# A change to a kernel

A Trainium2 kernel in raw Bass. Each change is traced through the code before it is run; then its result is given, and at the end why.

## The inputs

From the reference program:

~~~python
D_MODEL = 1024
BATCH = 1
SEQ = 256
DEPTH = 1
EPS = 1e-6
ROPE_THETA = 500000.0
Q_BLOCK = 128
MLA_HEADS = 8
MLA_Q_LORA = 256
MLA_KV_LORA = 128
MLA_NOPE = 64
MLA_ROPE = 32
MLA_V = 64
DSA_HEADS = 8
DSA_HEAD_DIM = 64
DSA_ROT = DSA_HEAD_DIM // 4
IDX_HEADS = 8
IDX_DIM = 64
IDX_ROT = IDX_DIM // 4
TOPK_MAX = 256
N_EXPERTS = 32
TOP_K = 4
D_FF = 1024
SWIGLU_LIMIT = 7.0
SWIGLU_ALPHA = 1.702
EXPERT_BLOCK = 256
IN_SPLITS = (MLA_Q_LORA, MLA_KV_LORA, MLA_ROPE,
             DSA_HEADS * DSA_HEAD_DIM, DSA_HEAD_DIM, DSA_HEAD_DIM,
             IDX_HEADS * IDX_DIM, IDX_DIM, IDX_HEADS,
             D_MODEL, D_MODEL)
D_IN = 256 + 128 + 32 + 512 + 64 + 64 + 512 + 64 + 8 + D_MODEL + D_MODEL
kernel_name = 'hybrid_mla_dsa_gated_moe_block'
_drawn_inputs = setup_inputs
def setup_inputs(seed: int = 0) -> dict:
    key = jax.random.key(seed)
    ks = jax.random.split(key, 20)
    f32 = jnp.float32
    L = DEPTH
    def nrm(k, shape, scale):
        return jax.random.normal(k, shape, f32) * scale
    def gain(k, shape):
        return 1.0 + 0.1 * jax.random.normal(k, shape, f32)
    return {
        'x': nrm(ks[0], (BATCH, SEQ, D_MODEL), 1.0),
        'positions': jnp.tile(jnp.arange(SEQ, dtype=jnp.int32)[None, :], (BATCH, 1)),
        'attn_norm_g': gain(ks[1], (L, D_MODEL)),
        'w_in': nrm(ks[2], (L, D_MODEL, D_IN), D_MODEL ** -0.5),
        'mla_q_norm_g': gain(ks[3], (L, MLA_Q_LORA)),
        'mla_w_uq': nrm(ks[4], (L, MLA_Q_LORA, MLA_HEADS * (MLA_NOPE + MLA_ROPE)), MLA_Q_LORA ** -0.5),
        'mla_kv_norm_g': gain(ks[5], (L, MLA_KV_LORA)),
        'mla_w_ukv': nrm(ks[6], (L, MLA_KV_LORA, MLA_HEADS * (MLA_NOPE + MLA_V)), MLA_KV_LORA ** -0.5),
        'w_branch_mla': nrm(ks[7], (L, MLA_HEADS * MLA_V, D_MODEL), (MLA_HEADS * MLA_V) ** -0.5),
        'w_branch_dsa': nrm(ks[8], (L, DSA_HEADS * DSA_HEAD_DIM, D_MODEL), (DSA_HEADS * DSA_HEAD_DIM) ** -0.5),
        'w_out': nrm(ks[9], (L, D_MODEL, D_MODEL), D_MODEL ** -0.5),
        'ffn_norm_g': gain(ks[10], (L, D_MODEL)),
        'router_w': nrm(ks[11], (L, D_MODEL, N_EXPERTS), D_MODEL ** -0.5),
        'router_b': nrm(ks[12], (L, N_EXPERTS), 0.01),
        'w_gate_up': nrm(ks[13], (L, N_EXPERTS, D_MODEL, 2 * D_FF), D_MODEL ** -0.5),
        'b_gate_up': nrm(ks[14], (L, N_EXPERTS, 2 * D_FF), 0.02),
        'w_down': nrm(ks[15], (L, N_EXPERTS, D_FF, D_MODEL), D_FF ** -0.5),
        'b_down': nrm(ks[16], (L, N_EXPERTS, D_MODEL), 0.02),
        'final_norm_g': gain(ks[17], (D_MODEL,)),
    }
def setup_inputs(seed=0):
    import zlib
    import numpy as np
    out = dict(_drawn_inputs(seed))
    spreads = {}
    factors = {'b_gate_up': 5.161, 'b_down': 5.973}
    for name, (base, spread) in spreads.items():
        noise = np.random.default_rng([zlib.crc32(name.encode()), seed]).standard_normal(out[name].shape)
        drawn = base * np.exp(spread * noise) if base else spread * noise
        out[name] = __import__('jax').numpy.asarray(drawn.astype(out[name].dtype))
    for name, factor in factors.items():
        out[name] = (out[name] * factor).astype(out[name].dtype)
    return out
~~~

## The kernel

This version passes the check below. Parts that the changes do not touch are left out, as marked.

~~~python
from contextlib import ExitStack
import numpy as np
import concourse.bass as bass
from concourse import mybir
ALU = mybir.AluOpType
ACT = mybir.ActivationFunctionType
AXX = mybir.AxisListType.X
F32 = mybir.dt.float32
F32R = mybir.dt.float32r
I32 = mybir.dt.int32
P = 128
TOKENS, D = 256, 1024
TT = TOKENS // P
EPS = 1e-6
# ... lines 15 to 19 left out
Q_LORA, KV_LORA, NOPE, ROPE, V_DIM = 256, 128, 64, 32, 64
QK = NOPE + ROPE
HD, ROT = 64, 16
# ... lines 23 to 29 left out
EXPERTS, EXP_K, FF = 32, 4, 1024
LIMIT, ALPHA = 7.0, 1.702
SLOTS = 64
CHUNKS = TOKENS // SLOTS
TABLE = EXPERTS * (CHUNKS + 1)
KC = D // P
BLK = 512
UNIT = KC * BLK
HALF = BLK // 2
RING = 6
FRONT_UNITS = 13
GU_UNITS, DN_UNITS = 4, 2
UNITS = GU_UNITS + DN_UNITS
SLOTS_W = 2 * UNITS
PARTS = {7: 2, 8: 2, 9: 4, 10: 4, 11: 4}
ORDER = (6, 7, 1, 8, 2, 3, 4, 9, 10, 5, 0, 11)
# ... lines 46 to 72 left out
def build(nc, x, positions, attn_norm_g, w_in, mla_q_norm_g, mla_w_uq, mla_kv_norm_g, mla_w_ukv,
# ... lines 74 to 77 left out
    with ctx:
        def sb(name, shape, dt=F32, scope=ctx):
            return scope.enter_context(nc.sbuf_tensor(name, shape, dt))
        def sem(name):
            return ctx.enter_context(nc.semaphore(name))
        cst = sb("cst", [P, KEPT])
        xs = sb("x_res", [P, TT, D])
        bias_gu = sb("bias_gu", [P, EXPERTS, 16])
        stat = sb("stat", [P, 16])
# ... lines 87 to 155 left out
        raw = sb("raw", [P, SLOTS_W, UNIT])
        gub = sb("gub", [P, 2, BLK])
        xT = sb("xT", [P, 4, 2, SLOTS])
        ev = sb("ev", [P, BLK])
# ... lines 160 to 164 left out
        scat = gated[:, :, :].rearrange("p t n -> p (t n)")
        final_g = raw[:, ORDER[0], 0:D]
        B = [ctx.enter_context(nc.psum_tensor(f"bank{i}", [P, BLK], F32)) for i in range(8)]
        ZB, TB, SB, VB = B[0:2], B[2:4], B[4:6], B[6:8]
        TURN = TB + SB
        IDX_BANKS = (SB, TB, SB)
        ACC, GU, PREP, DN = B[0:4], B[4:6], B[6], B[7]
        def const(name, rows=P):
# ... lines 173 to 188 left out
        part_in = {k: [sem(f"part_in{k}_{c}") for c in range(n - 1)] for k, n in PARTS.items()}
        raw_in = [sem(f"raw_in{i}") for i in range(SLOTS_W)]
        out_done = sem("out_done")
# ... lines 192 to 278 left out
        used = sem("used")
# ... lines 280 to 284 left out
        glu_ok = sem("glu_ok")
        lin_ok = sem("lin_ok")
        sig2_ok = sem("sig2_ok")
        prod_ok = sem("prod_ok")
        act_ok = sem("act_ok")
        dn_ev = sem("dn_ev")
        scat_ps = sem("scat_ps")
        sums_ok = sem("sums_ok")
        x1_in = sem("x1_in")
        yg_ok = sem("yg_ok")
        y_sq = sem("y_sq")
        y_ms = sem("y_ms")
# ... lines 297 to 303 stand in the diff
        w_uq_v = mla_w_uq[0].rearrange("(p c) n -> p c n", c=2)
        w_ukv_v = mla_w_ukv[0]
        w_br_v = [w[0].rearrange("(c p) n -> p c n", p=P) for w in (w_branch_mla, w_branch_dsa)]
# ... lines 307 to 312 stand in the diff
            return unit(n)[:, 0:KC * cols].rearrange("p (c n) -> p c n", c=KC)
        U_UP, U_G, U_BR, U_WO = 4, 5, 9, 11
        up_q = unit(U_UP)[:, 0:2 * HEADS * QK].rearrange("p (c n) -> p c n", c=2)
        up_kv = unit(U_UP)[:, 2 * HEADS * QK:2 * HEADS * QK + HEADS * (NOPE + V_DIM)]
        br_w = [unit(U_BR + i)[:, 0:4 * D].rearrange("p (c n) -> p c n", c=4) for i in range(2)]
        EXTRA = [16 if s in (1, U_UP % RING) else 0 for s in range(RING)]
        def landed_front(eng, n):
            eng.wait_ge(raw_in[n % RING], 16 * (n // RING + 1) + EXTRA[n % RING])
        def used_up(eng, n):
            if n < U_UP:
                eng.wait_ge(z_ps, 2 * n + 2)
# ... lines 324 to 327 left out
            elif n < U_WO:
                eng.wait_ge(br_ps, KC)
            else:
                eng.wait_ge(wo_ps, 3 + n - U_WO)
        FRONT_LOADS = [len([n for n in range(FRONT_UNITS) if n % RING == s]) for s in range(SLOTS_W)]
        def arrived(slot):
            return 16 * FRONT_LOADS[slot] + (EXTRA[slot] if slot < RING else 0)
        def landed_expert(eng, j, place):
            slot = ORDER[place % SLOTS_W]
            eng.wait_ge(raw_in[slot], 16 * j + (16 * (place // SLOTS_W + 1) + arrived(slot)))
            return raw[:, slot, :]
        def landed_part(eng, j, place, c):
            each = 4 // PARTS.get(place, 1)
            if c % each == 0 and c // each < PARTS.get(place, 1) - 1:
                eng.wait_ge(part_in[place][c // each], 16)
            elif c % each == 0:
                landed_expert(eng, j, place)
        def units_through_gate_up(i):
            if isinstance(i, int) and i == 0:
                return GU_UNITS
            return UNITS * i + (GU_UNITS - DN_UNITS)
        def units_through_down(i):
            return UNITS * i + (UNITS + GU_UNITS)
# ... lines 351 to 360 left out
        def _(sp):
            sp.dma_start(xs[:, 0, :], x[0, 0:P, :]).then_inc(x_in[0], 16)
            def load_front(n):
                if n >= RING:
                    used_up(sp, n - RING)
                done = raw_in[n % RING]
                if n == 0:
                    c0, w = Z_UNITS[0][0]
                    for cs, landed in zip(Z_FIRST, (*z_part, done)):
                        sp.dma_start(unit3(0, w)[:, cs, :], w_in_v[:, cs, c0:c0 + w]).then_inc(landed, 16)
                elif n == 1:
                    at = 0
                    for c0, w in Z_UNITS[1]:
                        sp.dma_start(unit3(1, 200)[:, :, at:at + w], w_in_v[:, :, c0:c0 + w]).then_inc(done, 16)
                        at += w
                elif n < 4:
                    c0, w = Z_UNITS[n][0]
                    sp.dma_start(unit3(n, w), w_in_v[:, :, c0:c0 + w]).then_inc(done, 16)
                elif n == U_UP:
                    sp.dma_start(up_kv, w_ukv_v).then_inc(done, 16)
                    sp.dma_start(up_q, w_uq_v).then_inc(done, 16)
                elif n < U_BR:
                    c0 = GATES_AT + (n - U_G) * BLK
                    sp.dma_start(unit3(n), w_in_v[:, :, c0:c0 + BLK]).then_inc(done, 16)
                elif n < U_WO:
                    sp.dma_start(br_w[n - U_BR], w_br_v[n - U_BR]).then_inc(done, 16)
                else:
                    c0 = (n - U_WO) * BLK
                    sp.dma_start(unit3(n), w_out_v[:, :, c0:c0 + BLK]).then_inc(done, 16)
            def load_gate_up(e, u, slot):
                sp.dma_start(raw[:, slot, :], w_gu_v[e, u // 2, :, u % 2 * UNIT:(u % 2 + 1) * UNIT]).then_inc(raw_in[slot], 16)
            def load_down(e, u, slot):
                sp.dma_start(raw[:, slot, :], w_dn_v[e, u]).then_inc(raw_in[slot], 16)
            load_front(0)
            sp.dma_start(xs[:, 1, :], x[0, P:2 * P, :]).then_inc(x_in[1], 16)
# ... lines 396 to 409 left out
            load_gate_up(0, 0, ORDER[0])
            sp.wait_ge(s_mx, 7)
            sp.wait_ge(pv_ps, 6)
            load_gate_up(0, 1, ORDER[1])
            used_up(sp, 7)
            load_gate_up(0, 2, ORDER[2])
            sp.wait_ge(s_mx, 12)
            load_gate_up(0, 3, ORDER[3])
            used_up(sp, 8)
            load_gate_up(1, 0, ORDER[4])
            sp.dma_start(rw[:, :, :], router_w[0].rearrange("(c p) n -> p c n", p=P)).then_inc(router_in, 16)
            for c in range(KC):
                sp.dma_start(g_ffn[:, c:c + 1], ffn_norm_g[0, c * P:(c + 1) * P].rearrange("(p a) -> p a", a=1)).then_inc(router_in, 16)
            used_up(sp, 9)
            load_gate_up(1, 1, ORDER[5])
            used_up(sp, 10)
            load_gate_up(1, 2, ORDER[6])
            load_gate_up(1, 3, ORDER[7])
            sp.wait_ge(br_ok, 2 * KC)
            load_down(0, 0, ORDER[8])
            used_up(sp, 11)
            load_down(0, 1, ORDER[9])
            used_up(sp, 12)
            load_gate_up(2, 0, ORDER[10])
            sp.wait_ge(lg_ps, 2)
            load_gate_up(2, 1, ORDER[11])
            def load_round(j, last):
                even = sp.snap((2 * j) % EXPERTS)
                odd = sp.snap((2 * j + 1) % EXPERTS)
                even_last = sp.snap((2 * j + (EXPERTS - 1)) % EXPERTS)
                even_next = sp.snap((2 * j + 2) % EXPERTS)
# ... lines 441 to 446 stand in the diff
                    for c in range(n):
                        at = slice(c * UNIT // n, (c + 1) * UNIT // n)
                        done = part_in[k][c] if c < n - 1 else raw_in[ORDER[k]]
                        sp.dma_start(raw[:, ORDER[k], at], src(at)).then_inc(done, 16)
                load(0, load_gate_up, even, 2)
                load(1, load_gate_up, even, 3)
                for u in range(DN_UNITS):
                    load(2 + u, load_down, even_last, u)
                if last:
                    for u in range(GU_UNITS):
# ... lines 457 to 464 stand in the diff
                    for u in range(DN_UNITS):
                        load(8 + u, load_down, even, u)
                    for u in range(DN_UNITS):
                        load(10 + u, load_gate_up, even_next, u)
            sp.wait_ge(n_ok, 1)
            pairs = sp.value_load(n_items[0:1, 1:2], min_val=EXPERTS // 2 - 2, max_val=EXPERTS * CHUNKS // 2 - 2) + 2
            with sp.Fori(1, pairs - 1) as j:
                load_round(j, False)
            load_round(pairs - 1, True)
            sp.wait_ge(used, SLOTS_W * pairs + (1 - SLOTS_W))
# ... lines 475 to 486 stand in the diff
            def gemm(o, lhs, rhs, n, start=True):
                for c in range(n):
                    mm = pe.matmul(o, lhs(c), rhs(c), start=start and c == 0, stop=c == n - 1)
                return mm
            def turned(o, src):
                return pe.transpose(o, src, ident)
            def open_clock(n):
                for _ in range(n):
                    pe.matmul(B[6][:, 0:P], work[:, 0, 0:P], work[:, 0, 0:P], start=True, stop=True)
            pe.wait_ge(warm_ok, 1)
            open_clock(5)
            pe.wait_ge(cst_in, 16)
            def turn_x(t):
                pe.wait_ge(x_in[t], 16)
                for c in range(KC):
                    tr = turned(B[2 + 2 * t + c // 4][:, (c % 4) * P:(c % 4 + 1) * P], xs[:, t, c:D:KC])
                    if c % 4 == 3:
                        tr.then_inc(hT_ps, 1)
            def spread_rstd():
                pe.wait_ge(diag_ok, TT)
                pe.wait_ge(rest_in, 16)
                for t in range(TT):
                    mm = pe.matmul(B[6][:, t * P:(t + 1) * P], const("ones"), diag[:, t, :], start=True, stop=True)
                mm.then_inc(rstd_ps, 1)
            z_n = 0
            def z_unit(n):
                nonlocal z_n
                w = sum(c for _, c in Z_UNITS[n])
                for t in range(TT):
# ... lines 516 to 523 left out
                    for c in range(KC):
# ... lines 525 to 532 left out
                        mm = pe.matmul(ZB[t][:, 0:w], hT[:, c, t * P:(t + 1) * P], unit3(n, w)[:, c, :],
                                       start=c == 0, stop=c == KC - 1)
                    mm.then_inc(z_ps, 1)
                    z_n += 1
            def scores(b):
                t, heads = BATCHES[b]
                w = P * (t + 1)
                for m, h in enumerate(heads):
                    mm = pe.matmul(SB[b % 2][:, m * w:(m + 1) * w], qmT[:, h, t * P:(t + 1) * P], kmT[:, h, 0:w],
                                   start=True, stop=True)
                mm.then_inc(s_ps, 1)
            def pair_scores(b, banks, signal):
                t = PAIR_BATCHES[b][0]
                w, n = P * (t + 1), len(PAIR_BATCHES[b][1])
                for m in range(n):
                    for k in range(2):
                        h = PAIR_BATCHES[b + k][1][m]
                        rows = slice(HD * k, HD * k + HD)
                        mm = pe.matmul(banks[k][:, m * w:(m + 1) * w], qT[rows, h // 2, t * P:(t + 1) * P], kT[rows, 0:w],
                                       start=True, stop=True)
                        if m == n - 1:
                            mm.then_inc(signal, 1)
# ... lines 555 to 565 left out
            def gate_block():
# ... lines 567 to 575 left out
                mm = gemm(ZB[g_n % 2][:, 0:TOKENS], lambda c: unit3(n)[:, c, a:a + P], lambda c: hT[:, c, :], KC)
                mm.then_inc(g_ps, 1)
# ... lines 578 to 619 left out
            for t in range(TT):
                at = slice(t * P, (t + 1) * P)
# ... lines 622 to 624 left out
                gemm(SB[1][:, 0:256], lambda c: c_qT[:, c, at], lambda c: up_q[:, c, BLK:768], 2).then_inc(up_ps, 1)
# ... lines 626 to 628 left out
                for j in range(2):
                    mm = gemm(VB[j][:, :], lambda c: c_kvT[:, at], lambda c: up_kv[:, j * BLK:(j + 1) * BLK], 1)
                mm.then_inc(up_ps, 1)
# ... lines 632 to 655 left out
            def turn_probs(b):
# ... lines 657 to 659 left out
                for m in range(4):
                    at = (m % 2) * 2 + m // 2 if b >= 8 else m
                    tr = turned(TB[b % 2][:, at * P:(at + 1) * P], prob[:, b % 2, m * P:(m + 1) * P])
                tr.then_inc(pT_ps, 1)
            def values(b):
                t, heads = BATCHES[b]
                pe.wait_ge(pT_ok, b + 1)
                for kt in range(t + 1):
                    for n, h in enumerate(heads):
                        m = n * (t + 1) + kt
                        half = V_DIM * (h % 2)
                        mm = pe.matmul(VB[t][half:half + V_DIM, (h // 2) * P:(h // 2 + 1) * P], v_ml[:, kt, h, :],
                                       probT[:, b % 2, m * P:(m + 1) * P], start=kt == 0, stop=kt == t)
                mm.then_inc(pv_ps, 1)
            def pair_values(b):
# ... lines 675 to 678 left out
                at = (heads[0] // 2) * P
                for kt in range(t + 1):
                    for k in range(2):
                        mm = pe.matmul(VB[t][V_DIM * k:V_DIM * (k + 1), at:at + n], z_kv[:, kt, HD:2 * HD],
                                       probT[:, (b + k) % 2, kt * n:(kt + 1) * n], start=kt == 0, stop=kt == t)
                        if kt == t:
                            mm.then_inc(pv_ps, 1)
# ... lines 686 to 721 left out
            def project(t, n, chunks=range(KC)):
                for c in chunks:
                    if t == 0 and n == 0:
                        pe.wait_ge(br_ok, 2 * (c + 1))
                    mm = pe.matmul(B[2 * t + n][:, :], mT[:, c, t * P:(t + 1) * P], unit3(U_WO + n)[:, c, :],
                                   start=c == 0, stop=c == KC - 1)
                if KC - 1 in chunks:
                    mm.then_inc(wo_ps, 1)
            def turn_x1(t, chunks, bank):
                pe.wait_ge(x1_ok, 2 * t + chunks[0] // 4 + 1)
# ... lines 732 to 734 left out
            def logits(t, chunks=range(KC)):
                for c in chunks:
                    mm = pe.matmul(B[t][:, 0:EXPERTS], x1T[:, c, t * P:(t + 1) * P], rw[:, c, :], start=c == 0, stop=c == KC - 1)
                if KC - 1 in chunks:
                    mm.then_inc(lg_ps, 1)
# ... lines 740 to 771 left out
            for t in range(TT):
                mm = pe.matmul(B[4][:, 0:EXPERTS], ones, sel[:, t, :], start=t == 0, stop=t == TT - 1)
            mm.then_inc(tot_ps, 1)
            def gather():
                for t in range(TT):
                    for half in range(2):
                        mm = pe.matmul(PREP[half * SLOTS:(half + 1) * SLOTS, :], onehot[:, t, :],
                                       xs[:, t, half * BLK:(half + 1) * BLK], start=t == 0, stop=t == TT - 1)
                mm.then_inc(gath_ps, 1)
            def turn_tokens(i):
                pe.wait_ge(gath_ev, i + 1)
                for c in range(4):
                    tr = turned(PREP[:, c * P:(c + 1) * P], ev[:, c:BLK:4])
# ... lines 785 to 795 left out
            pairs = pe.value_load(n_items[0:1, 1:2], min_val=EXPERTS // 2 - 2, max_val=EXPERTS * CHUNKS // 2 - 2) + 2
# ... lines 797 to 801 left out
            def scatter(i):
                pe.wait_ge(sc_ok, i + 1)
                pe.wait_ge(dn_ev, i + 1)
                for t in range(TT):
                    for half in range(2):
                        rows = slice(half * SLOTS, (half + 1) * SLOTS)
                        mm = pe.matmul(ACC[2 * t + half][:, :], scat[rows, t * P:(t + 1) * P], ev[rows, :],
                                       start=False, stop=True, skip_group_check=True)
                    mm.then_inc(scat_ps, 1)
            def start_sums():
                pe.wait_ge(gT_ok, 1)
                pe.wait_ge(bd_in, 16 * 5)
                for t in range(TT):
                    for n in range(2):
                        rows = slice((2 * t + n) * EXPERTS, (2 * t + n + 1) * EXPERTS)
                        mm = pe.matmul(ACC[2 * t + n][:, :], gateT[rows, t * P:(t + 1) * P], bd[rows, n * BLK:(n + 1) * BLK],
                                       start=True, stop=True)
                mm.then_inc(sums_ok, 1)
            def gate_up(j, odd, u, parted=False):
                i = 2 * j + odd
# ... lines 822 to 826 left out
                place = u if first else UNITS * odd - DN_UNITS + u
                w = raw[:, ORDER[place % SLOTS_W], :] if parted else landed_expert(pe, j, place)
                last = u == GU_UNITS - 1
                for k in range(2):
                    b, c = u // 2, 2 * (u % 2) + k
                    for pair in range(2):
                        if parted:
                            landed_part(pe, j, place, 2 * k + pair)
                        for half in range(2):
                            at = k * 2 * FF + pair * FF + half * BLK
                            mm = pe.matmul(GU[pair][half * SLOTS:(half + 1) * SLOTS, :], xT[:, c, b, :],
                                           w[:, at:at + BLK], start=u == 0 and k == 0, stop=last and k == 1)
                        if last and k == 1 and pair == 0:
                            mm.then_inc(glu_ps, 1)
                mm.then_inc(used, 1)
            def down(j, odd, u, parted=False, chunks=range(4)):
                i = 2 * j + odd
                pe.wait_ge(act_ok, i + 1)
                if u == 0 and (not isinstance(i, int) or i > 0):
                    pe.wait_ge(dn_ev, i)
                place = UNITS * odd + (UNITS + GU_UNITS - DN_UNITS) + u
                w = raw[:, ORDER[place % SLOTS_W], :] if parted else landed_expert(pe, j, place)
                for c in chunks:
                    if parted:
                        landed_part(pe, j, place, c)
                    for half in range(2):
                        at = c * D + half * BLK
                        mm = pe.matmul(DN[half * SLOTS:(half + 1) * SLOTS, :], actT[:, c, u, :], w[:, at:at + BLK],
# ... lines 855 to 887 stand in the diff
                    for c in range(4):
                        tr = turned(GU[pair][:, c * P:(c + 1) * P], ev_gu[:, pair, c:BLK:4])
                    tr.then_inc(turn_ps, 1)
            def next_tokens(i):
                pe.wait_ge(hot_ok, i + 2)
                if not isinstance(i, int) or i > 1:
                    pe.wait_ge(sc_ok, i - 1)
                gather()
            for u in range(GU_UNITS):
                gate_up(0, 0, u)
            next_tokens(0)
# ... lines 899 to 909 left out
            def item(j, odd):
                i = 2 * j + odd
                gate_up(j, odd, 0)
                turn_scatter(i - 2)
                gate_up(j, odd, 1)
                scatter(i - 2)
                gate_up(j, odd, 2)
                gate_up(j, odd, 3)
                next_tokens(i)
                down(j + (odd - 1), 1 - odd, 0)
                turn(i)
                turn_tokens(i + 1)
                down(j + (odd - 1), 1 - odd, 1)
            with pe.Fori(1, pairs - 1) as j:
                item(j, 0)
                item(j, 1)
            item(pairs - 1, 0)
            items = 2 * pairs
            gate_up(pairs - 1, 1, 0, True)
            turn_scatter(items - 3)
            gate_up(pairs - 1, 1, 1, True)
            scatter(items - 3)
            gate_up(pairs - 1, 1, 2, True)
            gate_up(pairs - 1, 1, 3, True)
            down(pairs - 1, 0, 0, True, range(2))
            turn(items - 1)
# ... lines 936 to 948 stand in the diff
            act.dma_start(cst[:, 0:P], consts[:, 0:P]).then_inc(cst_in, 16)
            act.dma_start(g_in[:, :], attn_norm_g[0].rearrange("(p c) -> p c", c=KC)).then_inc(g_in_in, 16)
            act.wait_ge(one_ok, 1)
            step(act.activation(stat[:, 15:16], stat[:, 14:15], ACT.Sqrt))
            for t in range(TT):
                act.wait_ge(x_in[t], 16)
                step(act.activation(sgT[:, 0:2, :, :].rearrange("p c a t -> p (c a t)"),
                                    xs[:, t, :], ACT.Square, accum_out=stat[:, t:t + 1]))
                act.copy(stat[:, 6:7], stat[:, t:t + 1]).then_inc(x_sq, 1)
                if t == 0:
                    for k in range(TT):
# ... lines 960 to 963 left out
                act.activation(stat[:, 4 + t:5 + t], stat[:, 2 + t:3 + t], ACT.Sqrt).then_inc(x_rt, 1)
            z_out = [lambda t: z_qi[:, t, :], lambda t: z_kv[:, t, :], lambda t: z_qb[:, t, :], lambda t: z_ml[:, t, :]]
            def z_evac(n):
                w = sum(c for _, c in Z_UNITS[n])
                for t in range(TT):
# ... lines 969 to 971 left out
                    act.activation(z_out[n](t), ZB[t][:, 0:w], ACT.Copy, scale=stat[:, t:t + 1]).then_inc(z_ok, 1)
# ... lines 973 to 977 left out
            for j in range(2):
                act.wait_ge(qi_ps, j + 1)
                act.copy(qT[:, 2 * j:2 * j + 2, :].rearrange("p j t -> p (j t)"), TB[j][:, :]).then_inc(qi_ok, 1)
            act.wait_ge(qi_ps, 3)
            act.copy(kT[:, :], VB[0][:, 0:TOKENS]).then_inc(qi_ok, 1)
            z_evac(3)
            g_n = 0
            def gate_evac():
                nonlocal g_n
                act.wait_ge(g_ps, g_n + 1)
                act.copy(sgT[:, g_n % KC, g_n // KC, :], ZB[g_n % 2][:, 0:TOKENS]).then_inc(g_ok, 1)
                g_n += 1
            for b in range(6):
# ... lines 991 to 993 left out
                act.activation(prob[:, b % 2, :], IDX_BANKS[b // 2][b % 2][:, :], ACT.Relu, scale=HD ** -0.5).then_inc(idx_rl, 1)
                if b - 1 in GATES_IDX:
                    gate_evac()
            for j in range(2):
                act.wait_ge(qd_ps, j + 1)
                act.copy(qT[:, 2 * j:2 * j + 2, :].rearrange("p j t -> p (j t)"), TB[j][:, :]).then_inc(qd_ok, 1)
            act.wait_ge(qd_ps, 3)
            act.copy(kT[:, :], VB[0][:, 0:TOKENS]).then_inc(qd_ok, 1)
            for t in range(TT):
                step(act.activation(probT[:, 0, 0:Q_LORA], z_ml[:, t, 0:Q_LORA],
                                    ACT.Square, accum_out=stat[:, 7 + t:8 + t]))
                step(act.activation(probT[:, 0, 0:KV_LORA], z_ml[:, t, Q_LORA:Q_LORA + KV_LORA],
                                    ACT.Square, accum_out=stat[:, 9 + t:10 + t]))
            act.copy(stat[:, 6:7], stat[:, 10:11]).then_inc(c_sq, 1)
            act.wait_ge(c_ms, 1)
            act.activation(stat[:, 7:11], stat[:, 7:11], ACT.Sqrt).then_inc(c_rt, 1)
# ... lines 1010 to 1013 left out
            for t in range(TT):
                act.wait_ge(up_ps, 2 * t + 1)
                q_flat = q_ml[:, t, :, :].rearrange("p h d -> p (h d)")
                act.activation(q_flat[:, 0:BLK], SB[0][:, :], ACT.Copy, scale=stat[:, 11 + t:12 + t]).then_inc(up_a, 1)
                act.activation(q_flat[:, BLK:768], SB[1][:, 0:256], ACT.Copy, scale=stat[:, 11 + t:12 + t]).then_inc(up_a, 1)
                act.wait_ge(up_ps, 2 * t + 2)
                for j in range(2):
                    src = VB[j][:, :].rearrange("p (h d) -> p h d", h=4)
                    act.activation(k_ml[:, t, 4 * j:4 * j + 4, 0:NOPE], src[:, :, 0:NOPE], ACT.Copy,
                                   scale=stat[:, 13 + t:14 + t]).then_inc(up_a, 1)
            gate_evac()
            for j in range(4):
                act.wait_ge(mT_ps, 2 * j + 1)
                act.copy(qmT[:, 2 * j:2 * j + 2, :].rearrange("p h t -> p (h t)"), TURN[2 * j % 4][0:QK, :]).then_inc(mq_ok, 1)
# ... lines 1028 to 1036 left out
            def out_of(b):
                if b % 6 in (1, 5):
                    act.wait_ge(pv_ps, b + 1)
                    t = BATCHES[b % 6][0]
                    to = mlaT if b < 6 else dsaT
                    act.copy(to[:, :, t * P:(t + 1) * P], VB[t][:, :].rearrange("p (j q) -> p j q", j=4)).then_inc(pv_ok, 1)
            exps(0)
            for b in range(12):
# ... lines 1045 to 1053 left out
                act.copy(probT[:, b % 2, :], TB[b % 2][:, :]).then_inc(pT_ok, 1)
            out_of(11)
            for mc in range(0, KC, 2):
                act.wait_ge(sg_ok, KC + mc + 2)
                act.activation(sgT[:, mc:mc + 2, :, :], sgT[:, mc:mc + 2, :, :], ACT.Sigmoid).then_inc(sig_ok, 1)
            def x1T_out(j, t, c0, n, bank):
                act.wait_ge(x1T_ps, j)
                act.copy(x1T[:, c0:c0 + n, t * P:(t + 1) * P], bank[:, 0:n * P].rearrange("p (c t) -> p c t", c=n)).then_inc(x1T_ok, 1)
            def x1_root(t):
                act.wait_ge(f_ms, t + 1)
                act.activation(stat[:, 4 + t:5 + t], stat[:, 2 + t:3 + t], ACT.Sqrt).then_inc(f_rt, 1)
            def x1_square(t, n):
                act.wait_ge(x1_ok, 2 * t + n + 1)
                at = slice(n * BLK, (n + 1) * BLK)
                act.activation(sq[:, at], xs[:, t, at], ACT.Square, scale=D ** -0.5,
                               accum_out=stat[:, 7 + 2 * t + n:8 + 2 * t + n]).then_inc(f_sq, 1)
# ... lines 1070 to 1082 left out
            def tokens_out(i):
                act.wait_ge(gath_ps, i + 1)
                act.copy(ev[:, :], PREP[:, :]).then_inc(gath_ev, 1)
            tokens_out(0)
            act.wait_ge(gT_ps, 1)
            act.copy(gateT[:, 0:TOKENS], B[3][:, 0:TOKENS]).then_inc(gT_ok, 1)
            act.wait_ge(n_ok, 1)
            items = act.value_load(n_items[0:1, 0:1], min_val=EXPERTS - 2, max_val=EXPERTS * CHUNKS - 2) + 2
            def scatter_out(i):
                act.wait_ge(sc_ps, i + 1)
                act.copy(scat, PREP[:, 0:TOKENS]).then_inc(sc_ok, 1)
            def glu_out(i):
# ... lines 1095 to 1097 left out
                act.copy(ev_gu[:, 0, :], GU[0][:, :]).then_inc(glu_ev, 1)
            def sigmoid(i):
                act.wait_ge(glu_ok, i + 1)
                act.activation(sig, glu, ACT.Sigmoid, scale=ALPHA).then_inc(sig2_ok, 1)
            def down_out(down_done):
                act.wait_ge(used, down_done)
                act.copy(ev[:, :], DN[:, :]).then_inc(dn_ev, 1)
# ... lines 1105 to 1108 left out
            tokens_out(2)
            sigmoid(1)
            down_out(units_through_down(0))
            with act.Fori(2, items - 1) as i:
                scatter_out(i - 2)
                glu_out(i)
                tokens_out(i + 1)
                sigmoid(i)
                down_out(units_through_down(i - 1))
            scatter_out(items - 3)
            glu_out(items - 1)
            sigmoid(items - 1)
# ... lines 1121 to 1153 stand in the diff
            def rotate(view, heads, half, every):
                ta, tb = (x[:, :, 0:heads, 0:2 * half] for x in (ropa, ropb))
                shape = [P, TT, heads, half]
                cos = trig[:, 0, :, 0:16:every].unsqueeze(2).to_broadcast(shape)
                sin = trig[:, 1, :, 0:16:every].unsqueeze(2).to_broadcast(shape)
                neg = nsin[:, :, 0:16:every].unsqueeze(2).to_broadcast(shape)
                x1, x2 = view[:, :, :, 0:half], view[:, :, :, half:2 * half]
                dve.tensor_tensor(ta[:, :, :, 0:half], x1, cos, ALU.mult)
                dve.tensor_tensor(ta[:, :, :, half:2 * half], x2, cos, ALU.mult)
                dve.tensor_tensor(tb[:, :, :, 0:half], x2, neg, ALU.mult)
                step(dve.tensor_tensor(tb[:, :, :, half:2 * half], x1, sin, ALU.mult))
                return dve.tensor_tensor(view, ta, tb, ALU.add)
            dve.memset(work[:, 0, 0:P], 0.0).then_inc(warm_ok, 1)
            dve.memset(stat[:, 14:15], 1.0).then_inc(one_ok, 1)
# ... lines 1168 to 1173 left out
            def x_rstd(t):
                dve.wait_ge(x_sq, t + 1)
                dve.tensor_scalar(stat[:, 2 + t:3 + t], stat[:, t:t + 1], 1.0 / D, EPS, ALU.mult, ALU.add).then_inc(x_ms, 1)
                dve.wait_ge(x_rt, t + 1)
                dve.reciprocal(stat[:, t:t + 1], stat[:, 4 + t:5 + t]).then_inc(x_rs, 1)
                dve.wait_ge(x_rs, t + 1)
                dve.tensor_scalar(diag[:, t, :], ident, stat[:, t:t + 1], None, ALU.mult).then_inc(diag_ok, 1)
# ... lines 1181 to 1193 left out
            step(dve.tensor_scalar(turns[:, 0], ang[:, 0], 1.0 / (2 * np.pi), 0.25, ALU.mult, ALU.add))
            step(dve.tensor_scalar(turns[:], turns[:], magic, None, ALU.add))
            step(dve.tensor_scalar(turns[:], turns[:], magic, None, ALU.subtract))
            rest = 2 * np.pi
            for _ in range(3):
                part = float((np.float32(rest).view(np.uint32) & np.uint32(0xFFFFF000)).view(np.float32))
                rest -= part
                step(dve.scalar_tensor_tensor(out=ang[:], in0=turns[:], scalar=-part, in1=ang[:], op0=ALU.mult, op1=ALU.add))
            step(dve.tensor_scalar(ang[:, 0], ang[:, 0], float(np.pi / 2), None, ALU.add))
# ... lines 1203 to 1217 left out
            for b in range(6):
# ... lines 1219 to 1221 left out
                for m, h in enumerate(heads):
# ... lines 1223 to 1225 left out
                    else:
                        ins = dve.scalar_tensor_tensor(out=score[:, t, 0:w], in0=src, scalar=w_idx[:, t, h:h + 1],
                                                       in1=score[:, t, 0:w], op0=ALU.mult, op1=ALU.add)
# ... lines 1229 to 1260 left out
            dve.tensor_scalar(stat[:, 9:11], stat[:, 9:11], 1.0 / KV_LORA, EPS, ALU.mult, ALU.add).then_inc(c_ms, 1)
# ... lines 1262 to 1268 left out
            dve.reciprocal(stat[:, 11:15], stat[:, 7:11]).then_inc(c_rs, 1)
# ... lines 1270 to 1273 left out
            for t in range(TT):
                dve.wait_ge(up_ps, 2 * t + 2)
                dve.wait_ge(up_a, 4 * t + 4)
                for j in range(2):
                    src = VB[j][:, :].rearrange("p (h d) -> p h d", h=4)
                    dve.tensor_scalar(v_ml[:, t, 4 * j:4 * j + 4, :], src[:, :, NOPE:NOPE + V_DIM],
                                      stat[:, 13 + t:14 + t], None, ALU.mult).then_inc(up_d, 1)
# ... lines 1281 to 1284 left out
            def masked(b):
                t, heads = (BATCHES + PAIR_BATCHES)[b]
                w, n = P * (t + 1), len(heads)
                scale = (QK if b < 6 else HD) ** -0.5
# ... lines 1289 to 1320 left out
            for mc in range(KC):
# ... lines 1322 to 1326 left out
                dve.tensor_tensor(mT[:, mc, :], sg[:, 0:TOKENS], sg[:, TOKENS:2 * TOKENS], ALU.add).then_inc(br_ok, 1)
            dve.wait_ge(router_in, 16 * (KC + 1))
# ... lines 1329 to 1331 left out
            def residual(t, n):
                dve.wait_ge(wo_ps, 2 * t + n + 1)
                at = slice(n * BLK, (n + 1) * BLK)
                dve.tensor_tensor(xs[:, t, at], xs[:, t, at], B[2 * t + n][:, :], ALU.add).then_inc(x1_ok, 1)
            def mean(t):
                dve.wait_ge(f_sq, 2 * t + 2)
                dve.tensor_scalar(stat[:, 2 + t:3 + t], stat[:, 7 + 2 * t:8 + 2 * t], stat[:, 8 + 2 * t:9 + 2 * t], EPS,
                                  ALU.add, ALU.add).then_inc(f_ms, 1)
# ... lines 1340 to 1395 left out
            for c in range(1, CHUNKS):
                last = dve.tensor_scalar(r_s[:, 0, c:c + 1], r_s[:, 0, 0:1], float(SLOTS * c), float(EXPERTS), ALU.is_gt, ALU.mult)
            step(last)
            step(dve.tensor_reduce(r_s[:, 0, 0:1], r_s[:, 0, 1:4], AXX, ALU.add))
            dve.tensor_scalar(n_items[:, 0:1], r_s[:, 0, 0:1], float(EXPERTS - 2), None, ALU.add)
            dve.tensor_scalar(n_items[:, 1:2], r_s[:, 0, 0:1], 0.5, float(EXPERTS // 2 - 2), ALU.mult, ALU.add).then_inc(n_ok, 1)
            dve.wait_ge(n_ok, 1)
            items = dve.value_load(n_items[0:1, 0:1], min_val=EXPERTS - 2, max_val=EXPERTS * CHUNKS - 2) + 2
# ... lines 1404 to 1406 left out
            def tokens_in(i):
                dve.wait_ge(xT_ps, i + 1)
                dve.tensor_tensor(xT[:, :, :, :], PREP[:, :].rearrange("p (c h s) -> p c h s", c=4, h=2),
                                  g_tok[:, :, :].rearrange("p h c -> p c h").unsqueeze(3).to_broadcast([P, 4, 2, SLOTS]),
                                  ALU.mult).then_inc(xT_ok, 1)
            def activate(i, last=False):
                e = i % EXPERTS if isinstance(i, int) else dve.snap(i % EXPERTS)
                def add_bias(pair):
                    dve.wait_ge(turn_ps, 2 * i + (pair + 1))
                    dve.tensor_tensor(gub[:, pair, :].rearrange("p (j s) -> p j s", s=SLOTS),
                                      GU[pair][:, :].rearrange("p (j s) -> p j s", s=SLOTS),
                                      bias_gu[:, bass.ds(e, 1), 8 * pair:8 * pair + 8].rearrange("p a j -> p (a j)")
                                      .unsqueeze(2).to_broadcast([P, 8, SLOTS]), ALU.add).then_inc(bias_ok, 1)
                    dve.wait_ge(bias_ok, 2 * i + (pair + 1))
                dve.wait_ge(used, units_through_gate_up(i))
                dve.tensor_copy(ev_gu[:, 1, :], GU[1][:, :]).then_inc(lin_ev, 1)
# ... lines 1423 to 1433 left out
                dve.scalar_tensor_tensor(out=lin, in0=lin, scalar=1.0, in1=glu, op0=ALU.add, op1=ALU.mult).then_inc(prod_ok, 1)
            def last_product(i):
                dve.wait_ge(prod_ok, i + 1)
                dve.wait_ge(sig2_ok, i + 1)
                dve.tensor_tensor(xT[:, :, :, :].rearrange("p c h s -> p (c h s)"), lin, sig, ALU.mult).then_inc(act_ok, 1)
            def product(i):
                dve.wait_ge(prod_ok, i + 1)
                dve.wait_ge(sig2_ok, i + 1)
                if not isinstance(i, int) or i > 0:
                    dve.wait_ge(used, units_through_down(i - 1))
# ... lines 1444 to 1451 left out
            for t in range(TT):
                for n in range(2):
                    at = slice(n * BLK, (n + 1) * BLK)
                    dve.tensor_tensor(ACC[2 * t + n][:, :], ACC[2 * t + n][:, :], xs[:, t, at], ALU.add).then_inc(x1_in, 1)
# ... lines 1456 to 1458 left out
            with dve.Fori(2, items - 1) as i:
                next_tokens(i)
                dve.wait_ge(scat_ps, 2 * i - 2)
                weigh_tokens(i - 1)
                activate(i)
                product(i)
            dve.wait_ge(scat_ps, 2 * items - 4)
            weigh_tokens(items - 2)
            activate(items - 1, last=True)
            last_product(items - 1)
            dve.wait_ge(scat_ps, 2 * items - 2)
            weigh_tokens(items - 1)
            dve.wait_ge(final_in, 32)
# ... lines 1472 to 1497 stand in the diff
            def rotate(view, heads, half, every):
                ta, tb = (x[:, :, 0:heads, 0:2 * half] for x in (ropc, ropd))
                shape = [P, TT, heads, half]
                cos = trig[:, 0, :, 0:16:every].unsqueeze(2).to_broadcast(shape)
                sin = trig[:, 1, :, 0:16:every].unsqueeze(2).to_broadcast(shape)
                neg = nsin[:, :, 0:16:every].unsqueeze(2).to_broadcast(shape)
                x1, x2 = view[:, :, :, 0:half], view[:, :, :, half:2 * half]
                pool.tensor_tensor(ta[:, :, :, 0:half], x1, cos, ALU.mult)
                pool.tensor_tensor(ta[:, :, :, half:2 * half], x2, cos, ALU.mult)
                pool.tensor_tensor(tb[:, :, :, 0:half], x2, neg, ALU.mult)
                step(pool.tensor_tensor(tb[:, :, :, half:2 * half], x1, sin, ALU.mult))
                return pool.tensor_tensor(view, ta, tb, ALU.add)
# ... lines 1510 to 1528 left out
            for g in range(2 * KC):
                pool.wait_ge(g_ok, g + 1)
                gate_of = sgT[:, g % KC, g // KC, :]
                pool.tensor_tensor(gate_of, gate_of, rstd_row, ALU.mult).then_inc(sg_ok, 1)
_INS = ['x', 'positions', 'attn_norm_g', 'w_in', 'mla_q_norm_g', 'mla_w_uq', 'mla_kv_norm_g', 'mla_w_ukv',
        'w_branch_mla', 'w_branch_dsa', 'w_out', 'ffn_norm_g', 'router_w', 'router_b',
        'w_gate_up', 'b_gate_up', 'w_down', 'b_down', 'final_norm_g']
def kernel(**inputs):
# ... lines 1537 to 1544 left out
    args.append(nc.dram_tensor("out_y", (1, TOKENS, D), F32, kind="ExternalOutput").ap())
# ... lines 1546 to 1548 left out
~~~

## The check

Each version is built for the chip and then run in the instruction-level simulator with its race detector on. The run must end, and the outputs must be finite and agree with the reference within bounds. A version can fail by a data race, a semaphore race, a deadlock, NaN or inf, wrong values, a read of memory that it has not written, or a refusal by the build. The simulator fills memory that was never written with NaN and refuses most reads of bytes that still belong to an earlier tile.

## Change 1, to the kernel above

~~~diff
--- before.py
+++ after.py
@@ -297,7 +297,7 @@
         y_rt = sem("y_rt")
         o_ok = sem("o_ok")
         fin_r = sem("fin_r")
-        half_ps = sem("half_ps")
+        last_ps = sem("last_ps")
         y_half = sem("y_half")
         o_act = sem("o_act")
         w_in_v = w_in[0].rearrange("(p c) n -> p c n", c=KC)
@@ -307,6 +307,7 @@
         w_out_v = w_out[0].rearrange("(c p) n -> p c n", p=P)
         w_gu_v = w_gate_up[0].rearrange("e (b p c) n -> e b p (c n)", b=2, c=4)
         w_dn_v = w_down[0].rearrange("e (b p c) n -> e b p (c n)", b=2, c=4)
+        w_dn_c = w_down[0].rearrange("e (b p c) n -> e b p c n", b=2, c=4)
         def unit(n):
             return front_raw[:, n % RING, :]
         def unit3(n, cols=BLK):
@@ -441,6 +442,13 @@
                 def load(k, start, e, u):
                     sp.wait_ge(used, SLOTS_W * j + (k + 1 - SLOTS_W))
                     start(e, u, ORDER[k])
+                def load_columns(k, e, q):
+                    sp.wait_ge(used, SLOTS_W * j + (k + 1 - SLOTS_W))
+                    for r in range(4):
+                        b, c = r // 2, 2 * (r % 2)
+                        to = raw[:, ORDER[k], 2 * r * BLK:(2 * r + 2) * BLK].rearrange("p (c n) -> p c n", c=2)
+                        done = part_in[k][r] if r < 3 else raw_in[ORDER[k]]
+                        sp.dma_start(to, w_dn_c[e, b, :, c:c + 2, q * BLK:(q + 1) * BLK]).then_inc(done, 16)
                 def load_parts(k, src):
                     sp.wait_ge(used, SLOTS_W * j + (k + 1 - SLOTS_W))
                     n = PARTS.get(k, 1)
@@ -457,8 +465,8 @@
                         load_parts(4 + u, lambda at: w_gu_v[odd, u // 2, :, u % 2 * UNIT + at.start:u % 2 * UNIT + at.stop])
                     for u in range(DN_UNITS):
                         load_parts(8 + u, lambda at: w_dn_v[even, u, :, at])
-                    for u in range(DN_UNITS):
-                        load_parts(10 + u, lambda at: w_dn_v[odd, u, :, at])
+                    for q in range(2):
+                        load_columns(10 + q, odd, q)
                 else:
                     for u in range(GU_UNITS):
                         load(4 + u, load_gate_up, odd, u)
@@ -475,12 +483,10 @@
             for n in range(2):
                 sp.dma_start(final_g[:, n * BLK:(n + 1) * BLK],
                              final_norm_g[n * BLK:(n + 1) * BLK].partition_broadcast(P)).then_inc(final_in, 16)
-            for n in range(2):
+            for k, (t, n) in enumerate(((0, 1), (0, 0), (1, 1))):
                 at = slice(n * BLK, (n + 1) * BLK)
-                sp.wait_ge(o_ok, n + 1)
-                sp.dma_start(out[0, 0:P, at], xs[:, 0, at]).then_inc(out_done, 16)
-            sp.wait_ge(o_ok, 3)
-            sp.dma_start(out[0, P:2 * P, 0:BLK], xs[:, 1, 0:BLK]).then_inc(out_done, 16)
+                sp.wait_ge(o_ok, k + 1)
+                sp.dma_start(out[0, t * P:(t + 1) * P, at], xs[:, t, at]).then_inc(out_done, 16)
             sp.wait_ge(out_done, 16 * 2 * TT)
         @block.tensor
         def _(pe):
@@ -855,33 +861,29 @@
                                        start=u == 0 and c == 0, stop=u == DN_UNITS - 1 and c == 3)
                 if 3 in chunks:
                     mm.then_inc(used, 1)
-            def last_down(j, u, chunks):
-                if u == 0:
+            def last_down(j, q, chunks):
+                if q == 0:
                     pe.wait_ge(act_ok, 2 * j + 2)
-                place = SLOTS_W - DN_UNITS + u
+                place = SLOTS_W - DN_UNITS + q
                 w = raw[:, ORDER[place], :]
-                for c in chunks:
-                    landed_part(pe, j, place, c)
-                    for q, bank in enumerate(GU):
-                        for half in range(2):
-                            at = c * D + half * BLK + q * HALF
-                            mm = pe.matmul(bank[half * SLOTS:(half + 1) * SLOTS, 0:HALF], xT[:, c, u, :], w[:, at:at + HALF],
-                                           start=u == 0 and c == 0, stop=u == DN_UNITS - 1 and c == 3)
-                        if u == DN_UNITS - 1 and c == 3 and q == 0:
-                            mm.then_inc(half_ps, 1)
-                    if c == 3:
+                for k in chunks:
+                    if k % 2 == 0:
+                        landed_part(pe, j, place, k // 2)
+                    for half in range(2):
+                        at = k * BLK + half * HALF
+                        mm = pe.matmul(GU[q][half * SLOTS:(half + 1) * SLOTS, 0:HALF], xT[:, k % 4, k // 4, :],
+                                       w[:, at:at + HALF], start=k == 0, stop=k == KC - 1)
+                    if k == KC - 1:
                         mm.then_inc(used, 1)
-            def last_scatter(i):
+            def last_scatter(i, q):
                 pe.wait_ge(sc_ok, i + 1)
-                for q in range(2):
-                    pe.wait_ge(dn_ev, i + (q + 1))
-                    for t in range(TT):
-                        for half in range(2):
-                            rows = slice(half * SLOTS, (half + 1) * SLOTS)
-                            mm = pe.matmul(ACC[2 * t + half][:, q * HALF:(q + 1) * HALF], scat[rows, t * P:(t + 1) * P],
-                                           ev[rows, q * HALF:(q + 1) * HALF], start=False, stop=True, skip_group_check=True)
-                        if q == 1:
-                            mm.then_inc(scat_ps, 1)
+                pe.wait_ge(dn_ev, i + (q + 1))
+                for t in range(TT):
+                    for half in range(2):
+                        rows = slice(half * SLOTS, (half + 1) * SLOTS)
+                        mm = pe.matmul(ACC[2 * t + q][:, half * HALF:(half + 1) * HALF], scat[rows, t * P:(t + 1) * P],
+                                       ev[rows, q * HALF:(q + 1) * HALF], start=False, stop=True, skip_group_check=True)
+                    mm.then_inc(last_ps, 1)
             def turn(i):
                 for pair in range(2):
                     pe.wait_ge((glu_ev, lin_ev)[pair], i + 1)
@@ -936,13 +938,15 @@
             down(pairs - 1, 0, 0, True, range(2, 4))
             down(pairs - 1, 0, 1, True)
             turn_scatter(items - 2)
-            last_down(pairs - 1, 0, range(2))
+            last_down(pairs - 1, 0, range(4))
             scatter(items - 2)
-            last_down(pairs - 1, 0, range(2, 4))
+            last_down(pairs - 1, 0, range(4, 8))
             last_down(pairs - 1, 1, range(2))
             turn_scatter(items - 1)
             last_down(pairs - 1, 1, range(2, 4))
-            last_scatter(items - 1)
+            last_scatter(items - 1, 0)
+            last_down(pairs - 1, 1, range(4, 8))
+            last_scatter(items - 1, 1)
         @block.scalar
         def _(act):
             step = stepper(act, act_step)
@@ -1121,33 +1125,33 @@
             down_out(units_through_down(items - 2))
             scatter_out(items - 2)
             step(act.activation(stat[:, 15:16], const("ones")[:, 0:1], ACT.Sqrt))
+            act.wait_ge(used, UNITS * items - 1)
+            act.copy(ev[:, 0:HALF], GU[0][:, 0:HALF]).then_inc(dn_ev, 1)
             scatter_out(items - 1)
-            act.wait_ge(half_ps, 1)
-            act.copy(ev[:, 0:HALF], GU[0][:, 0:HALF]).then_inc(dn_ev, 1)
-            act.wait_ge(used, UNITS * items)
-            act.copy(ev[:, HALF:BLK], GU[1][:, 0:HALF]).then_inc(dn_ev, 1)
             def squared(t, n):
                 act.activation(raw[:, ORDER[10 + n], t * BLK:(t + 1) * BLK], ACC[2 * t + n][:, :], ACT.Square,
                                scale=D ** -0.5, accum_out=stat[:, 7 + 2 * t + n:8 + 2 * t + n]).then_inc(y_sq, 1)
-            def y_root(t, n):
+            def y_root(t):
                 act.wait_ge(y_half, t + 1)
-                act.wait_ge(y_sq, 2 * t + 2)
-                act.activation(stat[:, 4 + t:5 + t], stat[:, 7 + 2 * t + n:8 + 2 * t + n], ACT.Sqrt,
+                act.wait_ge(y_sq, t + 3)
+                act.activation(stat[:, 4 + t:5 + t], stat[:, 8 + 2 * t:9 + 2 * t], ACT.Sqrt,
                                bias=stat[:, 2 + t:3 + t]).then_inc(y_rt, 1)
-            act.wait_ge(scat_ps, 2 * items - 1)
+            act.wait_ge(last_ps, 1)
             squared(0, 0)
+            act.wait_ge(yg_ok, 1)
+            squared(1, 0)
+            act.wait_ge(used, UNITS * items)
+            act.copy(ev[:, HALF:BLK], GU[1][:, 0:HALF]).then_inc(dn_ev, 1)
+            act.wait_ge(last_ps, 3)
             squared(0, 1)
-            y_root(0, 1)
-            act.wait_ge(scat_ps, 2 * items)
-            act.wait_ge(yg_ok, 1)
+            y_root(0)
+            act.wait_ge(yg_ok, 3)
             squared(1, 1)
-            act.wait_ge(yg_ok, 2)
-            squared(1, 0)
-            y_root(1, 0)
+            y_root(1)
             act.wait_ge(fin_r, 2)
-            act.activation(xs[:, 1, BLK:D], xs[:, 1, BLK:D], ACT.Copy, scale=stat[:, 1:2]).then_inc(o_act, 1)
+            act.activation(xs[:, 1, 0:BLK], xs[:, 1, 0:BLK], ACT.Copy, scale=stat[:, 1:2]).then_inc(o_act, 1)
             act.wait_ge(o_act, 1)
-            act.dma_start(out[0, P:2 * P, BLK:D], xs[:, 1, BLK:D]).then_inc(out_done, 16)
+            act.dma_start(out[0, P:2 * P, 0:BLK], xs[:, 1, 0:BLK]).then_inc(out_done, 16)
         @block.vector
         def _(dve):
             step = stepper(dve, dve_step)
@@ -1472,26 +1476,27 @@
             def with_gain(t, n):
                 at = slice(n * BLK, (n + 1) * BLK)
                 dve.tensor_tensor(xs[:, t, at], ACC[2 * t + n][:, :], final_g[:, at], ALU.mult).then_inc(yg_ok, 1)
-            def first_half(t, n):
-                dve.wait_ge(y_sq, 2 * t + 1)
-                dve.tensor_scalar(stat[:, 2 + t:3 + t], stat[:, 7 + 2 * t + n:8 + 2 * t + n], EPS, None, ALU.add).then_inc(y_half, 1)
+            def first_half(t):
+                dve.wait_ge(y_sq, t + 1)
+                dve.tensor_scalar(stat[:, 2 + t:3 + t], stat[:, 7 + 2 * t:8 + 2 * t], EPS, None, ALU.add).then_inc(y_half, 1)
             def inverse(t):
                 dve.wait_ge(y_rt, t + 1)
                 dve.reciprocal(stat[:, t:t + 1], stat[:, 4 + t:5 + t]).then_inc(fin_r, 1)
                 dve.wait_ge(fin_r, t + 1)
-            dve.wait_ge(scat_ps, 2 * items)
+            dve.wait_ge(last_ps, 2)
+            with_gain(1, 0)
+            first_half(0)
+            with_gain(0, 0)
+            first_half(1)
+            dve.wait_ge(last_ps, 4)
             with_gain(1, 1)
-            first_half(0, 0)
-            with_gain(1, 0)
             inverse(0)
-            for n in range(2):
-                at = slice(n * BLK, (n + 1) * BLK)
-                dve.scalar_tensor_tensor(out=xs[:, 0, at], in0=ACC[n][:, :], scalar=stat[:, 0:1], in1=final_g[:, at],
-                                         op0=ALU.mult, op1=ALU.mult).then_inc(o_ok, 1)
-            first_half(1, 1)
+            dve.scalar_tensor_tensor(out=xs[:, 0, BLK:D], in0=ACC[1][:, :], scalar=stat[:, 0:1], in1=final_g[:, BLK:D],
+                                     op0=ALU.mult, op1=ALU.mult).then_inc(o_ok, 1)
+            dve.wait_ge(yg_ok, 3)
+            dve.tensor_scalar(xs[:, 0, 0:BLK], xs[:, 0, 0:BLK], stat[:, 0:1], None, ALU.mult).then_inc(o_ok, 1)
             inverse(1)
-            dve.wait_ge(yg_ok, 2)
-            dve.tensor_scalar(xs[:, 1, 0:BLK], xs[:, 1, 0:BLK], stat[:, 1:2], None, ALU.mult).then_inc(o_ok, 1)
+            dve.tensor_scalar(xs[:, 1, BLK:D], xs[:, 1, BLK:D], stat[:, 1:2], None, ALU.mult).then_inc(o_ok, 1)
         @block.gpsimd
         def _(pool):
             step = stepper(pool, pool_step)
~~~

### Trace

1. The hunks in order.
 - Semaphore `half_ps` becomes `last_ps`.
 - `w_dn_c` is a five-dimensional view of `w_down`.
 - `load_columns` fills `raw` slots ORDER[10]=0 and ORDER[11]=11, using `part_in[10]`, `part_in[11]` and `raw_in`.
 - The last round calls it in place of `load_parts(10 + u, ...)`.
 - SP output order becomes (0,1), (0,0), (1,1).
 - `last_down` goes by column half q into GU[q]. `last_scatter(i, q)` writes ACC[2t+q] and increments `last_ps`.
 - The PE tail issues scatter 0 before the second half of column block 1.
 - The ACT tail reorders the `ev` copies, squares and roots.
 - The DVE tail reorders `with_gain`, `first_half`, `inverse` and the final scaling.

2. Does the new layout in `raw` match the matmul index? Part r uses b=r//2, c=2*(r%2), and columns 2r*512 to (2r+2)*512. For k=0, r=0 gives b=0, c=0. For k=5, r=2 gives b=1, c=0 and second row c=1; the operand is `xT[:, 1, 1, :]`. For k=7, r=3 gives b=1, c=3; the operand is `xT[:, 3, 1, :]`. The last part ends at column 8*512=4096=UNIT. Source and destination are both [128, 2, 512], at columns q*512. The layout agrees.

3. Do the arrival waits match? `landed_part(pe, j, place, k // 2)` at k=0,2,4 waits `part_in[place][0..2]` for 16. At k=6 it has c=3, so `landed_expert` waits `raw_in`, which gets one 16 for this place, as each other round gives it. Every part is waited for before its first matmul. Each slot is refilled under the same `used` threshold as before.

4. Does `used` keep its totals? `last_down` increments at k=7 of each q, two in all. `units_through_down(items-2)` = 6*items-2, so q=0 makes 6*items-1 and q=1 makes 6*items. ACT waits for exactly those values before reading GU[0] and GU[1].

5. Is `ev` free when ACT copies into `ev[:, 0:HALF]`? PE issues `scatter(items - 2)`, the reader of the older `ev`, before `last_down(..., 0, range(4, 8))`. The Trainium skill's TensorE page states that matmuls complete in program order, so `used` at 6*items-1 covers that scatter. The second copy touches columns 256 to 511, which scatter 0 does not read. `dn_ev` is items-1 before, then items, then items+1; `last_scatter` waits for i+(q+1) = items and items+1. Closed.

6. Could the new order deadlock? PE needs `sc_ok` items for scatter 0. ACT reaches `scatter_out(items - 1)` after the first copy, whose wait needs only q=0 of `last_down`, issued before `turn_scatter(items - 1)`. `weigh_tokens(items - 1)` waits `scat_ps` 2*items-2, which scatters 0 to items-2 supply. ACT then waits `last_ps` 1 and `yg_ok` 1; DVE gives the latter after `last_ps` 2, also from scatter 0. The second copy precedes ACT's wait for 3. No cycle appears in the printed lines.

7. Norm arithmetic. `squared(0,0)` writes stat 7, `squared(1,0)` stat 9, `squared(0,1)` stat 8, `squared(1,1)` stat 10, with `y_sq` 1 to 4 in that order. `first_half(0)` reads 7 after 1, and `first_half(1)` reads 9 after 2. `y_root(0)` waits 3 and reads 8 with bias stat 2; `y_root(1)` waits 4 and reads 10 with bias stat 3. These pairs are right.

8. Do ACT and DVE share an ACC bank? ACC[2]: DVE's `with_gain(1,0)` raises `yg_ok` to 1 before ACT squares it. ACC[0]: DVE's `with_gain(0,0)` follows `first_half(0)`, hence `y_sq` 1. ACC[3]: `yg_ok` 3 orders it. ACC[1]: DVE reads it after `y_rt` 1, which follows `squared(0,1)`. Meanwhile scatter 1 writes ACC[1] and ACC[3], not banks 0 and 2. Closed for engine against engine.

9. Do the square dumps hit live weights? Slot 0 takes t=0 and t=1 of n=0 after `last_ps`, past every read of place 10. Slot 11 is written after `used` 6*items. `final_g` is in slot ORDER[0]=6. Clear.

10. Outputs: `o_ok` 1, 2, 3 mark (0,1), (0,0), (1,1), as SP expects. ACT waits `yg_ok` 3 and `fin_r` 2 before scaling (1,0), then stores it. `out_done` reaches 64. Each DVE read of its own `xs` result has the `yg_ok` 3 wait, and `fin_r` covers the reciprocals.

11. Where does each scatter half land? `GU[q][half * SLOTS:...]` holds output columns q*512+half*256, so `ACC[2 * t + q][:, half * HALF:...]` is numerically the right place. But the operands are `scat[rows, ...]` and `ev[rows, ...]` with rows 0-63 for half 0 and 64-127 for half 1. These are different row tiles of the array. For q=0, t=0 both issue back to back into ACC[0], columns 0-255 and 256-511, over all 128 partitions. The removed lines used `ACC[2 * t + half]`, so each row tile stayed in its own bank.

12. Does anything part those two matmuls? The waits on `sc_ok` and `dn_ev` both precede the loop; no wait stands between half 0 and half 1, and `last_ps` is incremented only by half 1. The Trainium skill's PSUM page says that different row tiles may not access one bank at the same time, that the hardware does not arbitrate, and that this raises a collision at four or more fp32 columns per matmul. Here there are 256. Ordered completion does not help, since the tensor engine page has matmuls of different row tiles overlapping with starts about 4 ns apart. Disjoint columns do not help either, as the conflict is per bank and quadrant.

13. Do the other printed row-split matmuls behave so? `scatter` uses ACC[2t+half]; `start_sums` uses one bank per 32-row group; `pair_scores` uses `banks[k]` for rows HD*k. Each separates row tiles by bank. `last_down` splits only output partitions, with all 128 input rows, so it is a column split and is allowed. The new scatter alone puts two row tiles into one bank, four times over: ACC[0], ACC[2], ACC[1], ACC[3].

14. Weighing: layout, counts, statistics and cross-engine order all close. The remaining fault is the PSUM bank conflict between row tiles in `last_scatter`, met on every schedule since the pairs are adjacent. The values would be right if the pairs ran one after another, so the forecast depends on the conflict being checked within the tensor engine. The forecast is a report of a bank conflict at the first pair into ACC[0].

Verdict before the run: it fails with a data race (chance of passing: 35 in 100).

### Result

The version failed with a data race.

~~~text
PsumBankConflict: PSUM bank conflict (core 0): PE WRITE(bank0) and the earlier PE WRITE(bank0) both use PSUM bank 0, partitions 0-31, and nothing orders them: the earlier instruction is PE instruction #2829 and engine PE is only synchronized with PE instructions through #2824. PSUM collision: two Tensor Engine matmuls from different row tiles (stationary operands at SBUF partitions 0 and 64, tiling mode 64x128) write the same PSUM bank quadrant (partitions 0-127 and 0-127) without ordering. The PE array runs different row tiles of one tiling mode concurrently; on trn2 this is NRT error 1004 (PSUM_COLLISION) at 4 or more fp32 columns per matmul and silently wrong sums at 1-2 columns.
Prior Instruction I-1815 :  PE Matmult wait:S[dn_ev]>=R[PE_tmp_1687] out=[dt.float32@bank0_set:[[512, 128], [1, 256]]] in=[dt.float32@ev_set:[[512, 64], [1, 256]], dt.float32@gated_set:[[256, 64], [1, 128]]] start_tensor_calc=False stop_tensor_calc=True tile_size=(64, 128) tile_position=(0, 0) 
Current Instruction I-1816 :  PE Matmult out=[dt.float32@bank0_set+256:[[512, 128], [1, 256]]] in=[dt.float32@ev_set+32768:[[512, 64], [1, 256]], dt.float32@gated_set+16384:[[256, 64], [1, 128]]] start_tensor_calc=False stop_tensor_calc=True tile_size=(64, 128) tile_position=(64, 0)  update:S[last_ps]++1
~~~

## Trying a fix

Steps 11 and 12 found this fault. I-1815 is half 0 (position (0, 0), ev rows 0-63, behind dn_ev) and I-1816 is half 1 (position (64, 0), ev rows 64-127, updating last_ps), both in bank 0. Their order needs a PE wait on a matmul's increment or an explicit drain.

~~~diff
--- before.py
+++ after.py
@@ -879,10 +879,13 @@
                 pe.wait_ge(sc_ok, i + 1)
                 pe.wait_ge(dn_ev, i + (q + 1))
-                for t in range(TT):
-                    for half in range(2):
-                        rows = slice(half * SLOTS, (half + 1) * SLOTS)
+                for half in range(2):
+                    rows = slice(half * SLOTS, (half + 1) * SLOTS)
+                    if half == 1:
+                        pe.wait_ge(last_ps, 3 * q + 1)
+                    for t in range(TT):
                         mm = pe.matmul(ACC[2 * t + q][:, half * HALF:(half + 1) * HALF], scat[rows, t * P:(t + 1) * P],
                                        ev[rows, q * HALF:(q + 1) * HALF], start=False, stop=True, skip_group_check=True)
-                    mm.then_inc(last_ps, 1)
+                        if half == 1 or t == TT - 1:
+                            mm.then_inc(last_ps, 1)
             def turn(i):
                 for pair in range(2):
@@ -1137,5 +1140,5 @@
                 act.activation(stat[:, 4 + t:5 + t], stat[:, 8 + 2 * t:9 + 2 * t], ACT.Sqrt,
                                bias=stat[:, 2 + t:3 + t]).then_inc(y_rt, 1)
-            act.wait_ge(last_ps, 1)
+            act.wait_ge(last_ps, 2)
             squared(0, 0)
             act.wait_ge(yg_ok, 1)
@@ -1143,5 +1146,5 @@
             act.wait_ge(used, UNITS * items)
             act.copy(ev[:, HALF:BLK], GU[1][:, 0:HALF]).then_inc(dn_ev, 1)
-            act.wait_ge(last_ps, 3)
+            act.wait_ge(last_ps, 5)
             squared(0, 1)
             y_root(0)
@@ -1484,10 +1487,10 @@
                 dve.reciprocal(stat[:, t:t + 1], stat[:, 4 + t:5 + t]).then_inc(fin_r, 1)
                 dve.wait_ge(fin_r, t + 1)
-            dve.wait_ge(last_ps, 2)
+            dve.wait_ge(last_ps, 3)
             with_gain(1, 0)
             first_half(0)
             with_gain(0, 0)
             first_half(1)
-            dve.wait_ge(last_ps, 4)
+            dve.wait_ge(last_ps, 6)
             with_gain(1, 1)
             inverse(0)
~~~

Rows 0-63 now write both banks of a column block, and the PE wait for 1 or 4 holds rows 64-127 until those writes have completed. The increments are 1, 2, 3 and 4, 5, 6, so ACT waits for 2 and 5 and DVE for 3 and 6. No semaphore is added, and the new wait depends only on PE. The remaining risk is a fault in the ACT and DVE tail that the conflict hid; the trace closed those points, so a pass is likely. Chance of passing: 88 in 100.

The patched version passed the check.

The pass confirms that one PE wait between the row halves is enough for the check, and that the raised ACT and DVE counts fit; the patched version was not run on a chip. This cures the fault: half 1 now starts after half 0 has completed in both banks. It gives up any overlap of the two row tiles within a column block and keeps the change's early finish of banks 0 and 2. No hunk was tested alone.

## Why change 1 failed

The deciding rule is on the Trainium skill's PSUM page: different row tiles may not access one PSUM bank at the same time, and software has to order them. Before the change, the bank index `2 * t + half` protected these lines, as it still does in `scatter`: each row tile kept to its own bank. On a chip the skill gives error 1004 at four or more fp32 columns, and here there are 256.

The trace in hindsight. The forecast was right in kind and in place: a bank conflict at the first pair into bank 0. Steps 11 to 13 decided it, and they hold. Recounted: `used` reaches 6*items-1 and 6*items, `dn_ev` items and items+1, `out_done` 64. The failing run settles the doubt left in step 14, whether the checker looks for conflicts within the tensor engine: it does. The pass of the patched version, which keeps the weight layout, the `used` counts and the order of the ACT and DVE tails, agrees with steps 2 to 10 in the simulator. Step 6 limited its deadlock claim to the printed lines.

To carry over. When a change re-maps which PSUM bank a matmul with a split contraction writes, check that matmuls of one tiling mode on different stationary row ranges (here 0-63 and 64-127) do not write the same 32-partition quadrant of one bank without a semaphore wait or an explicit drain between them, even on disjoint columns.
